# A change to a kernel

A Trainium2 kernel in Tile. Each change is traced through the code before it is run; then its result is given, and at the end why.

## The inputs

From the reference program:

~~~python
D_MODEL = 1024
BATCH = 1
SEQ = 1024
DEPTH = 1
ATT_HEADS = 4
ATT_HEAD_DIM = 64
ATT_Q_WIDTH = ATT_HEADS * 2 * ATT_HEAD_DIM
ATT_V_DIM = 2 * ATT_HEAD_DIM
ATT_V_WIDTH = ATT_HEADS * ATT_V_DIM
ROPE_THETA = 10000.0
Q_BLOCK = 128
SUBLN_EPS = 1e-5
CONV_WIDTH = D_MODEL // 2
CONV_K = 3
N_BRANCHES = 2
IN_SIZES = (ATT_Q_WIDTH, ATT_Q_WIDTH, ATT_V_WIDTH, CONV_WIDTH, CONV_WIDTH, CONV_WIDTH, N_BRANCHES * D_MODEL)
IN_COLS = sum(IN_SIZES)
N_GROUPS = 4
EXPERTS_PER_GROUP = 8
N_EXPERTS = N_GROUPS * EXPERTS_PER_GROUP
TOP_K = 2
EXPERT_FF = D_MODEL // 2
MOE_BLOCK = 128
LN_EPS = 1e-5
DEEPNORM_ALPHA = (2.0 * DEPTH) ** 0.25
DEEPNORM_BETA = (8.0 * DEPTH) ** -0.25
kernel_name = "hybrid_diffattn_shortconv_hmoe_deepnorm"
~~~

The reference program's inputs, by name, type and shape:

~~~text
x: float32 [1, 1024, 1024]
positions: int32 [1, 1024]
w_in: float32 [1, 1024, 5120]
b_gate: float32 [1, 2048]
lambda_q1: float32 [1, 64]
lambda_k1: float32 [1, 64]
lambda_q2: float32 [1, 64]
lambda_k2: float32 [1, 64]
subln_g: float32 [1, 128]
w_o_att: float32 [1, 512, 1024]
conv_w: float32 [1, 3, 512]
w_o_conv: float32 [1, 512, 1024]
w_mix_out: float32 [1, 1024, 1024]
ln1_g: float32 [1, 1024]
ln1_b: float32 [1, 1024]
w_router_group: float32 [1, 1024, 4]
b_router_group: float32 [1, 4]
w_router_expert: float32 [1, 1024, 32]
b_router_expert: float32 [1, 32]
w_exp_gate: float32 [1, 32, 1024, 512]
w_exp_up: float32 [1, 32, 1024, 512]
w_exp_down: float32 [1, 32, 512, 1024]
ln2_g: float32 [1, 1024]
ln2_b: float32 [1, 1024]
~~~

## The kernel

This version passes the check below. Parts that the changes do not touch are left out, as marked.

~~~python
import math
from contextlib import ExitStack
import numpy as np
import concourse.bass as bass
import concourse.tile as tile
from concourse import mybir
from concourse.bass_types import dram_disjoint_views
from concourse.masks import make_identity
from concourse._compat import with_exitstack
F32 = mybir.dt.float32
F32R = mybir.dt.float32r
BF16 = mybir.dt.bfloat16
# ... lines 13 to 16 left out
AX = mybir.AxisListType
PSUM = bass.MemoryType.PSUM
DRAM = bass.MemoryType.DRAM
P = 128
S = 1024
D = 1024
NT = S // P
KD = D // P
DW = D + 2
HEADS = 4
ALPHA = 2.0 ** 0.25
# ... lines 28 to 30 left out
MAGIC = 1.5 * 2.0 ** 23
# ... lines 32 to 35 left out
N_EXP = 32
NR = 40
LIMITS = (32.0, 64.0, 128.0, 160.0, 192.0)
LOT = 16
LOTS = 13
LOT_BITS = 4
# ... lines 42 to 46 left out
SLOT = list(range(RAW_BUFS))
# ... lines 48 to 64 left out
def constants(K):
    nc, tc = K.nc, K.tc
    G, V = nc.gpsimd, nc.vector
    const = K.const
    K.ident = const.tile([P, P], F32, name="ident")
    make_identity(nc, K.ident)
    K.cols = const.tile([P, 48], F32, name="cols")
    K.lam = const.tile([P, 2], F32, name="lam")
    K.epss = const.tile([P, 1], F32, name="epss")
    K.epsc = const.tile([P, 1], F32, name="epsc")
    G.memset(K.epsc, EPS)
    K.one1 = const.tile([P, 1], F32, name="one1")
    K.maskb = const.tile([P, P], BF16, name="maskb")
    K.identb = const.tile([P, P], BF16, name="identb")
    V.tensor_copy(K.identb, K.ident)
    K.ssq = const.tile([P, HEADS, NT], F32, name="ssq")
    K.L = const.tile([P, NT, 40], F32, name="L")
    K.gm = const.tile([P, NT, 8], F32, name="gm")
    K.em = const.tile([P, NT, 8], F32, name="em")
    K.aw = const.tile([P, NT, 2], F32, name="aw")
    K.second = const.tile([P, 256], F32, name="second")
    K.gidx = const.tile([P, 256], I32, name="gidx")
    K.sidx = const.tile([P, 256], I32, name="sidx")
    K.cmax = const.tile([P, 1], I32, name="cmax")
    K.cnt = const.tile([P, 32], I32, name="cnt")
    K.kind = const.tile([P, 32], I32, name="kind")
    dram = K.dram
    K.h_dram = dram.tile([S, DW], F32, name="h_dram")
    K.y_dram = dram.tile([2 * S, D], F32, name="y_dram")
    K.y_views = dram_disjoint_views(K.y_dram, 2 * N_EXP)
    K.g_dram = dram.tile([P, 16, S], F32, name="g_dram")
    K.z_dram = dram.tile([P, 4, S], F32, name="z_dram")
def small_inputs(K, tab, ps):
    nc = K.nc
    V, A, G, T, SY = nc.vector, nc.scalar, nc.gpsimd, nc.tensor, nc.sync
# ... lines 100 to 117 left out
    V.reduce_sum(lsum, lprod, axis=AX.X)
# ... lines 119 to 131 left out
    G.affine_select(mf, mf, pattern=[[-1, P]], compare_op=ALU.is_ge, fill=-3.0e38, base=0, channel_multiplier=1)
# ... lines 133 to 159 left out
def first_part(K, stL, stR):
    nc, tc = K.nc, K.tc
    V, A, G, T, SY = nc.vector, nc.scalar, nc.gpsimd, nc.tensor, nc.sync
# ... lines 163 to 167 left out
    K.qp = K.stM.enter_context(tc.tile_pool(name="qp", bufs=2, side="left", reuse_waits="tile"))
# ... lines 169 to 173 left out
    qkv = sr.enter_context(tc.tile_pool(name="qkv", bufs=1, side="right"))
    ks = [qkv.tile([P, 4, 512], F32, name=f"ks{g}") for g in range(2)]
    vs = qkv.tile([P, NT, 512], F32, name="vs")
    w1 = sr.enter_context(tc.tile_pool(name="w1", bufs=2, side="right"))
    s2 = ExitStack()
    w2 = s2.enter_context(tc.tile_pool(name="w2", bufs=2, side="right"))
    def piece(pool, src, k):
        raw = pool.tile([P, D], F32, name="wr")
        hi = pool.tile([P, D], F32R, name="wh")
        lo = pool.tile([P, D], F32R, name="wl")
        SY.dma_start(raw.rearrange("p (k f) -> p k f", k=k), src.rearrange("(k p) f -> p k f", p=P))
        split(hi, lo, raw)
        return hi.rearrange("p (k f) -> p k f", k=k), lo.rearrange("p (k f) -> p k f", k=k)
    with ExitStack() as st:
        tab = st.enter_context(tc.tile_pool(name="tab", bufs=1, side="right"))
        tmp = st.enter_context(tc.tile_pool(name="tmpB", bufs=2, side="right"))
# ... lines 190 to 194 left out
        def load_x(tb):
            xr = tmp.tile([P, D], F32, name="xr", bufs=3)
            SY.dma_start(xr, x2[tb * P:(tb + 1) * P, :])
            for kg in range(2):
                ps = pst.tile([P, 4, P], F32, name="ps")
                for k in range(4):
                    kk = kg * 4 + k
                    T.transpose(ps[:, k], xr[:, kk * P:(kk + 1) * P], ident)
# ... lines 203 to 206 left out
        pv = pst.tile([P, 4, P], F32, name="ps")
        qt, kt = small_inputs(K, tab, pv.rearrange("p a b -> p (a b)"))
        def rope(dst, ps, tabs, tb, v0):
# ... lines 210 to 212 left out
            sb = sn[:, tb][:, None, :].to_broadcast([P, 4, 32])
            u = tmp.tile([P, 2, 4, 32], F32, name="ropeu")
            V.tensor_mul(o.rearrange("p v (a d) -> p v a d", a=2), t.rearrange("p v (a d) -> p v a d", a=2),
                         ct[:, tb][:, None, None, :].to_broadcast([P, 4, 2, 32]))
            V.tensor_mul(u[:, 0], t[:, :, 32:64], sb)
            V.tensor_mul(u[:, 1], t[:, :, 0:32], sb)
            G.tensor_sub(o[:, :, 0:32], o[:, :, 0:32], u[:, 0])
            G.tensor_add(o[:, :, 32:64], o[:, :, 32:64], u[:, 1])
        for c in range(6):
# ... lines 222 to 224 left out
            for tb in range(NT):
# ... lines 226 to 228 left out
                ts = slice(tb * P, (tb + 1) * P)
                for k in range(KD):
                    T.matmul(ps, xh[:, k, ts], wh[k], start=k == 0, stop=False)
                    T.matmul(ps, xh[:, k, ts], wl[k], start=False, stop=False)
                    T.matmul(ps, xl[:, k, ts], wh[k], start=False, stop=k == KD - 1)
                if c < 2:
                    rope(qs, ps, qt, tb, (c % 2) * 4)
                elif c < 4:
                    rope(ks, ps, kt, tb, (c % 2) * 4)
                else:
                    A.copy(vs[:, tb, (c % 2) * 256:(c % 2) * 256 + 256], ps)
    def load_cols(pool, c0):
        return piece(pool, w_in2[:, c0:c0 + P], KD)
    def proj_T(ps, w, half):
        hi, lo = w
        hs = slice(half * 512, half * 512 + 512)
        for k in range(KD):
            T.matmul(ps, hi[:, k], xh[:, k, hs], start=k == 0, stop=False)
            T.matmul(ps, hi[:, k], xl[:, k, hs], start=False, stop=False)
            T.matmul(ps, lo[:, k], xh[:, k, hs], start=False, stop=k == KD - 1)
    cols = K.cols
    with ExitStack() as st:
        cv = st.enter_context(tc.tile_pool(name="cv", bufs=2, side="right", reuse_waits="tile"))
        pc = st.enter_context(tc.tile_pool(name="pc", bufs=5, space=PSUM, reuse_waits="tile"))
        n = 0
        for c in range(4):
# ... lines 255 to 259 left out
            u = cv.tile([P, S + 2], F32, name="u")
            G.memset(u[:, 0:2], 0.0)
            y = cv.tile([P, S], F32, name="y")
            for half in range(2):
                hs = slice(half * 512, half * 512 + 512)
                pcc = pc.tile([P, 512], F32, name="pc")
                proj_T(pcc, wcc, half)
                A.copy(y[:, hs], pcc)
            for half in range(2):
                hs = slice(half * 512, half * 512 + 512)
                pcx = pc.tile([P, 512], F32, name="pc")
                proj_T(pcx, wcx, half)
                V.tensor_mul(u[:, 2 + half * 512:514 + half * 512], y[:, hs], pcx)
            for half in range(2):
                hs = slice(half * 512, half * 512 + 512)
                b = half * 512
                V.tensor_scalar_mul(y[:, hs], u[:, b:b + 512], cols[:, c:c + 1])
                for j in (1, 2):
                    V.scalar_tensor_tensor(y[:, hs], u[:, b + j:b + j + 512], cols[:, j * 4 + c:j * 4 + c + 1],
                                           y[:, hs], op0=ALU.mult, op1=ALU.add)
                pcb = pc.tile([P, 512], F32, name="pc")
                proj_T(pcb, wcb, half)
                V.tensor_mul(y[:, hs], y[:, hs], pcb)
            SY.dma_start(K.z_dram[:, c], y)
    s2.close()
    K.psg = K.stP.enter_context(tc.tile_pool(name="psg", bufs=2, space=PSUM, reuse_waits="tile"))
    K.ps1 = K.stP.enter_context(tc.tile_pool(name="ps1", bufs=1, space=PSUM, reuse_waits="tile"))
# ... lines 287 to 289 left out
    kq = sr.enter_context(tc.tile_pool(name="kq", bufs=2, side="right", reuse_waits="tile"))
    pp = sr.enter_context(tc.tile_pool(name="pp", bufs=2, side="right", reuse_waits="tile"))
    sm = sr.enter_context(tc.tile_pool(name="sm", bufs=4, side="right", reuse_waits="tile"))
    LO, HI = slice(0, 64), slice(64, 128)
    def prep(h):
        kh = [kq.tile([P, S], F32R, name=f"kh{m}") for m in range(2)]
        kl = kq.tile([P, S], F32R, name="kl")
        qh = [kq.tile([P, S], F32R, name=f"qh{m}") for m in range(2)]
        for src, is_k in ((ks, True), (qs, False)):
            for g in range(2):
                gs = slice(g * 512, g * 512 + 512)
                ps = ps1.tile([P, 512], F32, name="tp")
                for b in range(4):
                    T.transpose(ps[:, b * P:(b + 1) * P], src[g][:, b, h * P:(h + 1) * P], ident)
                for m, (a, b) in enumerate(((LO, HI), (HI, LO))):
                    if is_k:
                        A.copy(kh[m][a, gs], ps[a])
                        V.tensor_sub(kl[a, gs], ps[a], kh[m][a, gs].bitcast(F32))
                        G.tensor_copy(kh[m][b, gs], kh[m][a, gs].bitcast(F32))
                    else:
                        A.copy(qh[m][a, gs], ps[a])
                        V.tensor_sub(qh[m][b, gs], ps[a], qh[m][a, gs].bitcast(F32))
        return [(kh[m], kl[a], qh[m], a) for m, a in enumerate((LO, HI))]
    def scores(maps, i):
# ... lines 314 to 316 left out
        for m in range(2):
            kh, kl, qh, a = maps[m]
            ps = psc.tile([P, S], F32, name="sc")
            for c in range(0, kw, 512):
                n = max(256, min(512, kw - c))
                q = qh[:, i * P:(i + 1) * P]
                T.matmul(ps[:, c:c + n], q, kh[:, c:c + n], start=True, stop=False)
                if c + 512 >= kw:
                    T.matmul(ps[:, i * P:kw], K.identb, K.maskb, start=False, stop=False, skip_group_check=True)
                T.matmul(ps[:, c:c + n], q[a], kl[:, c:c + n], start=False, stop=True)
            nm = sm.tile([P, 1], F32, name="nm")
            V.tensor_reduce(nm, ps[:, 0:kw], axis=AX.X, op=ALU.max, negate=True)
            p = pp.tile([P, S], F32, name=f"p{m}")
            A.activation(p[:, 0:kw], ps[:, 0:kw], AF.Exp, bias=nm, scale=1.0, accum_out=s[:, m:m + 1])
            res.append(p)
        return res, s
    def values(h, i, res, s):
# ... lines 334 to 336 left out
        V.reciprocal(r, s)
        V.tensor_mul(r, r, K.lam)
        A.activation(p0[:, 0:kw], p0[:, 0:kw], AF.Copy, scale=r[:, 0:1])
        V.scalar_tensor_tensor(p0[:, 0:kw], p1[:, 0:kw], r[:, 1:2], p0[:, 0:kw], op0=ALU.mult, op1=ALU.add)
        ct = pp.tile([P, S], F32, name="ct", bufs=1)
        po = ps1.tile([P, 512], F32, name="po")[:, 0:P]
        for g in range(0, i + 1, 4):
            nb = min(4, i + 1 - g)
            ps = ps1.tile([P, 512], F32, name="tp")
            for b in range(nb):
                T.transpose(ps[:, b * P:(b + 1) * P], p0[:, (g + b) * P:(g + b + 1) * P], ident)
            V.tensor_copy(ct[:, g * P:(g + nb) * P], ps[:, 0:nb * P])
            for b in range(nb):
                kb = g + b
                T.matmul(po, ct[:, kb * P:(kb + 1) * P], vs[:, kb, h * P:(h + 1) * P], start=kb == 0, stop=kb == i)
        A.copy(qs[i // 4][:, i % 4, h * P:(h + 1) * P], po)
        junk = kq.tile([P, P], F32, name="junk", bufs=1)
        A.activation(junk, po, AF.Square, accum_out=K.ssq[:, h, i:i + 1])
    def order(h):
        return range(NT) if h + 1 < HEADS else range(NT - 1, -1, -1)
    def head_scale(hs):
        A.activation(K.ssq[:, hs], K.ssq[:, hs], AF.Sqrt, bias=K.epss, scale=1.0 / P)
        V.reciprocal(K.ssq[:, hs], K.ssq[:, hs])
        for h in range(hs.start, hs.stop):
            for g in range(2):
                o = qs[g][:, :, h * P:(h + 1) * P]
                (G if h + 1 < HEADS else V).tensor_mul(o, o, K.ssq[:, h, g * 4:g * 4 + 4][:, :, None]
                                                       .to_broadcast([P, 4, P]))
    gw = {}
    def gates(n):
# ... lines 367 to 369 left out
        ps = psg.tile([P, 512], F32, name="psg")
        proj_T(ps, gw["w"], half)
        t = pp.tile([P, 512], F32, name="gt")
        A.activation(t, ps, AF.Tanh, bias=cols[:, 12 + c:13 + c], scale=0.5)
        SY.dma_start(K.g_dram[:, c, half * 512:half * 512 + 512], t)
# ... lines 375 to 377 left out
    for h in range(HEADS):
        for i in order(h):
            cur = scores(maps, i)
            for _ in range(2 if n < 8 else 1):
# ... lines 382 to 387 left out
            if pend is not None:
# ... lines 389 to 394 left out
    head_scale(slice(0, HEADS - 1))
    values(*pend)
    K.head_scale = head_scale
    K.conv0 = [psg.tile([P, 512], F32, name="psg") for _ in range(2)]
# ... lines 399 to 401 left out
def open_proj(K, stL, w1, piece):
    nc, tc = K.nc, K.tc
    K.mgA = K.stM.enter_context(tc.tile_pool(name="mgA", bufs=4, side="left", reuse_waits="tile"))
    K.m = [K.mgA.tile([P, 2, KD, P], F32R, name="m") for _ in range(4)]
    K.stZ = ExitStack()
    zp = K.stZ.enter_context(tc.tile_pool(name="zp", bufs=1, side="left", reuse_waits="tile"))
    K.zh = zp.tile([P, 4, S], F32R, name="zh")
    K.zl = zp.tile([P, 4, S], F32R, name="zl")
    for c in range(4):
        t = w1.tile([P, S], F32, name="wr")
# ... lines 412 to 414 left out
    K.wo_first = [(hi[:, :, 0:P], lo[:, :, 0:P])]
def out_T(K, ps, w, ah, al):
    hi, lo = w
    for k in range(4):
        for a, wt in ((ah, hi), (al, hi), (ah, lo)):
            for half in range(2):
                hs = slice(half * 512, half * 512 + 512)
                K.nc.tensor.matmul(ps[half], wt[:, k], a[:, k, hs], start=k == 0 and wt is hi and a is ah,
                                   stop=k == 3 and wt is lo)
def projections(K, stR):
    nc, tc = K.nc, K.tc
    V, A, G, T, SY = nc.vector, nc.scalar, nc.gpsimd, nc.tensor, nc.sync
    ident, cols = K.ident, K.cols
    K.tp = K.stZ.enter_context(tc.tile_pool(name="tpD", bufs=4, side="left", reuse_waits="tile"))
    K.wo = K.stZ.enter_context(tc.tile_pool(name="wo", bufs=1, side="left", reuse_waits="tile"))
    K.mgB = K.stM.enter_context(tc.tile_pool(name="mgB", bufs=4, side="right", reuse_waits="tile"))
    K.m += [K.mgB.tile([P, 2, KD, P], F32R, name="m") for _ in range(4)]
    K.wm0 = stR.enter_context(tc.tile_pool(name="wm0", bufs=1, side="right", reuse_waits="tile"))
    with ExitStack() as st:
        op = st.enter_context(tc.tile_pool(name="op", bufs=1, side="right", reuse_waits="tile"))
        oh = op.tile([P, 4, S], F32R, name="oh")
        ol = op.tile([P, 4, S], F32R, name="ol")
# ... lines 437 to 439 left out
        def pair():
            turn[0] += 1
            if turn[0] % 3 == 0:
                return [K.psg.tile([P, 512], F32, name="psg") for _ in range(2)]
            pa = pya.tile([P, S], F32, name="pa")
            return [pa[:, 0:512], pa[:, 512:1024]]
        def load_wo(w, d):
            raw = wo.tile([P, 4, P], F32, name="wor", bufs=2)
            SY.dma_start(raw, w[0][:, d * P:(d + 1) * P].rearrange("(k p) f -> p k f", p=P))
            hi = wo.tile([P, 4, P], F32R, name="woh", bufs=3)
            lo = wo.tile([P, 4, P], F32R, name="wol", bufs=3)
            split_into(nc, hi, lo, raw)
            return hi, lo
        def conv(d):
            t1 = K.tp.tile([P, S], F32, name="t")
            SY.dma_start(t1, K.g_dram[:, 8 + d])
            ps = K.conv0
            if d > 0:
                w = load_wo(K.w_o_conv, d)
                ps = pair()
                out_T(K, ps, w, K.zh, K.zl)
            for half in range(2):
                hs = slice(half * 512, half * 512 + 512)
                V.scalar_tensor_tensor(t1[:, hs], t1[:, hs], 1.0, ps[half], op0=ALU.add, op1=ALU.mult)
            return t1
        def att(d, t1):
            w = load_wo(K.w_o_att, d)
            t0 = K.tp.tile([P, S], F32, name="t")
            SY.dma_start(t0, K.g_dram[:, d])
            pa = pair()
            out_T(K, pa, w, oh, ol)
            for half in range(2):
                hs = slice(half * 512, half * 512 + 512)
                V.scalar_tensor_tensor(t0[:, hs], t0[:, hs], 1.0, pa[half], op0=ALU.add, op1=ALU.mult)
            V.tensor_add(t0, t0, t1)
            for tb in range(NT):
                ts = slice(tb * P, (tb + 1) * P)
                m = K.m[tb]
                A.activation(m[:, 0, d], t0[:, ts], AF.Copy, scale=0.5)
                V.scalar_tensor_tensor(m[:, 1, d], t0[:, ts], 0.5, m[:, 0, d].bitcast(F32), op0=ALU.mult,
                                       op1=ALU.subtract)
        for h in range(HEADS):
            if h == HEADS - 1:
                K.head_scale(slice(h, h + 1))
            for g in range(2):
                gs = slice(g * 512, g * 512 + 512)
                ps = K.ps1.tile([P, 512], F32, name=("tp", "po")[g])
                for b in range(4):
                    T.transpose(ps[:, b * P:(b + 1) * P], K.qs[g][:, b, h * P:(h + 1) * P], ident)
                A.activation(oh[:, h, gs], ps, AF.Copy, scale=cols[:, 28:29])
                V.scalar_tensor_tensor(ol[:, h, gs], ps, cols[:, 28:29], oh[:, h, gs].bitcast(F32),
                                       op0=ALU.mult, op1=ALU.subtract)
        t1 = conv(0)
        for d in range(8):
            nxt = conv(d + 1) if d + 1 < 8 else None
            att(d, t1)
            t1 = nxt
    K.stZ.close()
def mixing(K, stL, stR):
    nc, tc = K.nc, K.tc
    V, A, G, T, SY = nc.vector, nc.scalar, nc.gpsimd, nc.tensor, nc.sync
    ident = K.ident
    rp = stR.enter_context(tc.tile_pool(name="rp", bufs=1, side="right", reuse_waits="tile"))
    st = ExitStack()
    pm = st.enter_context(tc.tile_pool(name="pm", bufs=2, space=PSUM, reuse_waits="tile"))
    rps = st.enter_context(tc.tile_pool(name="rps", bufs=1, space=PSUM, reuse_waits="tile"))
    wm1 = stR.enter_context(tc.tile_pool(name="wm1", bufs=1, side="right", reuse_waits="tile"))
    wm = []
    for k in range(KD):
        raw = K.wm0.tile([P, D], F32, name="wmr", bufs=2)
        SY.dma_start(raw, K.w_mix[0][k * P:(k + 1) * P, :])
        pool = K.wm0 if k < 2 else wm1
        hi = pool.tile([P, D], F32R, name=f"wmh{k}")
        lo = pool.tile([P, D], F32R, name=f"wml{k}")
        split_into(nc, hi, lo, raw)
        wm.append((hi, lo))
    lg = rp.tile([P, D], F32, name="lg")
    SY.dma_start(lg, K.ln1_g.to_broadcast([P, D]))
    lb = rp.tile([P, D], F32, name="lb")
    SY.dma_start(lb, K.ln1_b.to_broadcast([P, D]))
    wr = rp.tile([P, KD, NR], F32, name="wr")
    G.memset(wr, 0.0)
    SY.dma_start(wr[:, :, 0:4], K.w_rg[0].rearrange("(k p) c -> p k c", p=P))
    SY.dma_start(wr[:, :, 8:40], K.w_re[0].rearrange("(k p) c -> p k c", p=P))
    rb = rp.tile([P, 40], F32, name="rb")
    G.memset(rb, -3.0e38)
    SY.dma_start(rb[:, 0:4], K.b_rg.to_broadcast([P, 4]))
    SY.dma_start(rb[:, 8:40], K.b_re.to_broadcast([P, 32]))
    pb = rps.tile([P, P], F32, name="pl")
    for k in range(KD):
        bb = rp.tile([P, P], F32, name="bb", bufs=2)
        V.tensor_copy(bb, K.cols[:, 40 + k:41 + k].to_broadcast([P, P]))
        T.matmul(pb[:, 0:NR], bb, wr[:, k], start=k == 0, stop=k == KD - 1)
    V.tensor_add(rb, rb, pb[:, 0:40])
    V.tensor_mul(wr[:, :, 0:40], wr[:, :, 0:40], K.cols[:, 32:40][:, :, None].to_broadcast([P, KD, 40]))
    io = rp.tile([P, P], F32, name="io")
# ... lines 536 to 543 stand in the diff
    ids = rp.tile([P, NT, 2], F32, name="ids")
    G.iota(ids, pattern=[[P, NT], [S, 2]], base=-4095, channel_multiplier=1, allow_small_or_imprecise_dtypes=True)
    trf = rp.tile([P, P], F32, name="trf")
    G.memset(trf, 1.0)
    G.affine_select(trf, trf, pattern=[[1, P]], compare_op=ALU.is_gt, fill=0.0, base=0, channel_multiplier=-1)
    tri = rp.tile([P, P], BF16, name="tri")
    V.tensor_copy(tri, trf)
    one = rp.tile([P, P], BF16, name="one")
    G.memset(one, 1.0)
    acc = rp.tile([P, 32], BF16, name="acc")
    G.memset(acc, 0.0)
    tab2 = rps.tile([P, 256], F32, name="tabp")
    def product(tbs):
        pss = [pm.tile([P, D], F32, name="pm") for _ in tbs]
        for k in range(KD):
            hi, lo = wm[k]
            for tb, ps in zip(tbs, pss):
                mh, ml = K.m[tb][:, 0], K.m[tb][:, 1]
                for i, (a, w) in enumerate(((mh, hi), (mh, lo), (ml, hi))):
                    for half in range(2):
                        hs = slice(half * 512, half * 512 + 512)
                        T.matmul(ps[:, hs], a[:, k], w[:, hs], start=k == 0 and i == 0,
                                 stop=k == KD - 1 and i == 2)
        return pss
    def norm(tb, ps):
        ts = slice(tb * P, (tb + 1) * P)
        xr = rp.tile([P, D], F32, name="xr", bufs=2)
# ... lines 571 to 590 stand in the diff
        A.activation(xr, r, AF.Square, accum_out=mu[:, 2:3])
        A.activation(mu[:, 3:4], mu[:, 2:3], AF.Sqrt, bias=K.epsc, scale=1.0 / D)
        V.reciprocal(mu[:, 3:4], mu[:, 3:4])
# ... lines 594 to 604 stand in the diff
        V.scalar_tensor_tensor(L, pl[:, 0:40], rstd, rb, op0=ALU.mult, op1=ALU.add)
# ... lines 606 to 611 stand in the diff
        V.tensor_mul(sel, L[:, 8:40].rearrange("p (g e) -> p g e", g=4), oh[:, :, None].to_broadcast([P, 4, 8]))
        es = t([8], F32, "es")
        V.reduce_sum(es, sel.rearrange("p g e -> p e g"), axis=AX.X)
# ... lines 615 to 620 stand in the diff
        V.tensor_tensor(E, io[:, 0:32][:, None, :].to_broadcast([P, 2, 32]),
                        ef[:, :, None].to_broadcast([P, 2, 32]), op=ALU.is_equal)
        sb = t([32], BF16, "sb")
        V.tensor_add(sb, E[:, 0], E[:, 1])
# ... lines 625 to 654 stand in the diff
        load_raw(K, len(K.RAW) - 1)
# ... lines 656 to 707 stand in the diff
        s = (K.w_eg[0], K.w_eu[0])[j % 2][e, (j // 2) * 512:(j // 2) * 512 + 512]
    else:
        s = K.w_ed[0][e, (j - 4) * 256:(j - 3) * 256]
    return s.rearrange("(k p) f -> p k f", p=P)
def piece_view(t, p):
    return t.rearrange("p (k f) -> p k f", k=4 if p % 6 < 4 else 2)
def load_raw(K, p):
    K.nc.sync.dma_start(piece_view(K.RAW[SLOT[p]][:, 0:2048], p), src_piece(K, ORDER[p // 6], p % 6))
def load_next(K, p):
    if p in NEXT:
        load_raw(K, NEXT[p])
def experts(K):
    nc, tc = K.nc, K.tc
    V, A, G, T, SY = nc.vector, nc.scalar, nc.gpsimd, nc.tensor, nc.sync
    ident = K.ident
    h_dram, y_dram = K.h_dram, K.y_dram
    gidx, sidx, cnt = K.gidx, K.sidx, K.cnt
    E = N_EXP
    NP = 6 * E
    view = piece_view
    def split(hi, lo, raw):
        split_into(nc, hi, lo, raw)
    def gcol(e, b=0):
        return gidx[:, b * E + ORDER[e]:b * E + ORDER[e] + 1]
    def scol(e, b=0):
        return sidx[:, b * E + ORDER[e]:b * E + ORDER[e] + 1]
    def weight(w, xs, second):
        V.scalar_tensor_tensor(w, xs[:, D + 1:DW], second, xs[:, D:D + 1], op0=ALU.mult, op1=ALU.add)
    def wcol(e, b=0):
        w = ep.tile([P, 1], F32, name=f"w{b}")
        weight(w, (XS, XS2)[b][e % X_BUFS], K.second[:, b * E + ORDER[e]:b * E + ORDER[e] + 1])
        return w
    def gather(xs, gi):
        G.indirect_dma_start(out=xs, out_offset=None, in_=h_dram,
                             in_offset=bass.IndirectOffsetOnAxis(ap=gi, axis=0),
                             bounds_check=S - 1, oob_is_err=False)
    def scatter(y, si, out=y_dram):
        G.indirect_dma_start(out=out, out_offset=bass.IndirectOffsetOnAxis(ap=si, axis=0), in_=y,
                             in_offset=None, bounds_check=2 * S - 1, oob_is_err=False)
    def mm(ps, xt, kx, w, first, last, n=4, fs=slice(0, 512)):
        xh, xl = xt
        hi, lo = w
        for k in range(n):
            T.matmul(ps, xh[:, kx + k], hi[:, k, fs], start=first and k == 0, stop=False)
            T.matmul(ps, xh[:, kx + k], lo[:, k, fs], start=False, stop=False)
            T.matmul(ps, xl[:, kx + k], hi[:, k, fs], start=False, stop=last and k == n - 1)
    with ExitStack() as st:
        rawC = K.stM.enter_context(tc.tile_pool(name="rawC", bufs=1, side="right", reuse_waits="tile"))
        rawB = K.stM.enter_context(tc.tile_pool(name="rawB", bufs=1, side="left", reuse_waits="tile"))
        xs = [rawB.tile([P, DW], F32, name=f"xs{i}") for i in range(2 * X_BUFS - 2)]
        for t in xs:
            G.memset(t, 0.0)
        for i, pool in enumerate([rawB] * RAW_B + [rawC] * RAW_C):
            K.RAW.append(pool.tile([P, 2048], F32, name=f"raw{RAW_A + i}"))
        rows = [K.RAW[i][:, c * D:c * D + D] for i in range(RAW_ROWS) for c in range(2)]
        G.memset(K.RAW[0][:, 2048:2 * DW], 0.0)
        XS, XS2 = xs[0::2] + [K.RAW[0][:, 0:DW]], xs[1::2] + [K.RAW[0][:, DW:2 * DW]]
        Y, yr = rows[2:5], rows[5]
        wp = st.enter_context(tc.tile_pool(name="wexp", bufs=1, side="left", reuse_waits="tile"))
        ep = st.enter_context(tc.tile_pool(name="ep", bufs=2, side="left", reuse_waits="tile"))
        pac = st.enter_context(tc.tile_pool(name="pac", bufs=1, space=PSUM, reuse_waits="tile"))
        ptp = st.enter_context(tc.tile_pool(name="ptp", bufs=3, space=PSUM, reuse_waits="tile"))
        RAW = K.RAW
        WS = [(wp.tile([P, 1024], F32R, name=f"whi{i}"), wp.tile([P, 1024], F32R, name=f"wlo{i}"))
              for i in range(W_BUFS)]
        XF = wp.tile([P, KD, P], F32, name="xf")
        XT = (wp.tile([P, KD, P], F32R, name="xh"), wp.tile([P, KD, P], F32R, name="xl"))
        XF2 = wp.tile([P, KD, P], F32, name="xf2")
        class Halves:
            def __init__(self, e):
                self.e, self.n, self.res = e, 0, []
            def fill(self, used):
                while self.n < min(used + W_BUFS, 10):
                    j, c = 1 + self.n // 2, self.n % 2
                    raw = RAW[SLOT[6 * self.e + j]]
                    hi, lo = WS[self.n % W_BUFS]
                    split(hi, lo, raw[:, c * 1024:c * 1024 + 1024])
                    k = 2 if j < 4 else 1
                    self.res.append((hi.rearrange("p (k f) -> p k f", k=k), lo.rearrange("p (k f) -> p k f", k=k)))
                    self.n += 1
        def x_tr(g):
            pt = ptp.tile([P, 4, P], F32, name="ptp")
            xs = XS[x_tr.e % X_BUFS]
            for k in range(4):
                T.transpose(pt[:, k], xs[:, (g * 4 + k) * P:(g * 4 + k + 1) * P], ident)
            return pt
        def x_put(pt, g):
            gs = slice(g * 4, g * 4 + 4)
            A.copy(XT[0][:, gs], pt)
            A.copy(XF[:, gs], pt)
            V.tensor_sub(XT[1][:, gs], pt, XT[0][:, gs].bitcast(F32))
        class NextX:
            def __init__(self, e):
                self.e, self.pt = e + 1, []
            def tr(self):
                if self.e < E:
                    x_tr.e = self.e
                    self.pt.append(x_tr(len(self.pt)))
            def put(self):
                for g, pt in enumerate(self.pt):
                    x_put(pt, g)
        def bank(i):
            return pac.tile([P, 512], F32, name=f"acc{i}")
# ... lines 811 to 820 left out
        def lot_cases(e):
            for case in tc.Switch({t: lots[e] for t in (mybir.EngineType.Pool, mybir.EngineType.SP)}, 1 << LOT_BITS):
                n = (min(case, LOTS - 1) + 1) * LOT if case + 1 < LOTS else 2 * P
                with tc.manual_schedule():
                    yield min(n, P), max(n - P, 0)
        class Rows:
            def __init__(self, e, xf, c0, m, yb):
                self.yb = yb
                self.raw = [view(RAW[SLOT[6 * e + j]][:, 0:2048], j) for j in range(6)]
                self.x = [xf[:, k, c0:c0 + m] for k in range(KD)]
                self.m, self.gu = m, [None, None]
            def gate_up(self, j, f):
# ... lines 833 to 835 left out
                for k in range(4):
                    for q in range(P // m):
                        w = self.raw[2 * j + (1 if q * m < 64 else 0)]
                        fs = HALF[f if m == 64 else q % 2]
                        T.matmul(self.gu[f][q * m:q * m + m, 0:256], self.x[j * 4 + k], w[:, k, fs],
# ... lines 841 to 844 left out
            def end(self):
                self.s = ep.tile([64, 512], F32, name="sr", bufs=1)
                self.h = ep.tile([P, 4, 64], F32, name="hr", bufs=1)[:, :, 0:self.m]
                for f in range(self.m // 32):
                    self.gate_up(1, f)
                    fs = HALF[f]
                    A.activation(self.s[:, fs], self.gu[f][64:128, 0:256], AF.Silu)
                    V.tensor_mul(self.s[:, fs], self.s[:, fs], self.gu[f][0:64, 0:256])
            def h_tr(self, fs):
                for f in fs:
                    pt = ptp.tile([P, 4, P], F32, name="ptp")
                    for k in range(2):
                        T.transpose(pt[:, k, 0:64], self.s[:, (f * 2 + k) * P:(f * 2 + k + 1) * P], ident[0:64, 0:64])
                    if self.m == 64:
                        V.tensor_copy(self.h[:, f * 2:f * 2 + 2], pt[:, 0:2, 0:64])
                    else:
                        V.tensor_copy(self.h.rearrange("p (f k) t -> p f k t", f=2),
                                      pt[:, 0:2, 0:64].rearrange("p k (f t) -> p f k t", f=2))
            def down(self, j):
# ... lines 864 to 867 left out
                for k in range(2):
                    for c in range(P // m):
                        T.matmul(self.yp[c * m:c * m + m, 0:n], self.h[:, j * 2 + k],
                                 self.raw[4 + j][:, k, c * n:c * n + n], start=j == 0 and k == 0,
                                 stop=j == 1 and k == 1)
            def put(self, y, xs, wt, r):
                m = self.m
                n = 8 * m
                for c in range(P // m):
                    cs = slice(c * n, c * n + n)
                    V.scalar_tensor_tensor(y[r:r + m, cs], self.yp[c * m:c * m + m, 0:n], wt[r:r + m],
                                           xs[r:r + m, cs], op0=ALU.mult, op1=ALU.add)
        HALF = (slice(0, 256), slice(256, 512))
        def small_arm(e, m):
# ... lines 882 to 884 left out
            last = m // 32 - 1
            with tc.manual_schedule():
# ... lines 887 to 892 left out
                r.h_tr(range(last))
                nx.tr()
                r.h_tr(range(last, last + 1))
# ... lines 896 to 901 left out
        def arm(e, more):
# ... lines 903 to 905 left out
            nr, last = sum(more), len(more) - 1
            def load(j):
                load_next(K, p0 + j)
            with tc.manual_schedule():
                g, u = bank(0), [bank(1), bank(2)]
                w = Halves(e)
                raw = view(RAW[SLOT[p0]][:, 0:2048], 0)
                w.fill(0)
                for k in range(4):
                    T.matmul(g, XF[:, k], raw[:, k], start=k == 0, stop=False)
# ... lines 916 to 924 left out
                A.activation(s, g, AF.Silu)
# ... lines 926 to 931 left out
                def h_tr(f):
                    pt = ptp.tile([P, 4, P], F32, name="ptp")
                    for k in range(2):
                        T.transpose(pt[:, k], s[:, (f * 2 + k) * P:(f * 2 + k + 1) * P], ident)
                    return pt
                def h_put(pt, f):
                    fs = slice(f * 2, f * 2 + 2)
                    A.copy(hh[:, fs], pt[:, 0:2])
                    V.tensor_sub(hl[:, fs], pt[:, 0:2], hh[:, fs].bitcast(F32))
# ... lines 941 to 944 left out
                def down(k):
                    for c in range(2):
                        mm(yp[c], (hh, hl), k, w.res[6 + k], k == 0, k == 3, n=1,
                           fs=slice(c * 512, c * 512 + 512))
                    w.fill(7 + k)
                def finish():
                    y, w = Y[e % Y_BUFS], wcol(e)
                    for c in range(2):
                        cs = slice(c * 512, c * 512 + 512)
                        V.scalar_tensor_tensor(y[:, cs], yp[c], w, XS[e % X_BUFS][:, cs], op0=ALU.mult,
                                               op1=ALU.add)
# ... lines 956 to 971 left out
                else:
                    for g in range(2):
                        pt = ptp.tile([P, 4, P], F32, name="ptp")
                        for k in range(4):
                            T.transpose(pt[:, k, 0:nr], XS2[e % X_BUFS][0:nr, (g * 4 + k) * P:(g * 4 + k + 1) * P],
                                        ident[0:nr, 0:nr])
                        A.copy(XF2[:, g * 4:g * 4 + 4, 0:nr], pt[:, :, 0:nr])
# ... lines 979 to 983 left out
                    for i, r in enumerate(rest):
                        r.begin()
                        if i == last:
# ... lines 987 to 989 left out
                        if i == last:
# ... lines 991 to 1002 left out
                        for j in range(2):
                            r.down(j)
                            if i == last:
                                load(4 + j)
                        r.put(yr, XS2[e % X_BUFS], w1, sum(more[:i]))
        kinds, lots = {}, {}
        def load_kind(e):
            v = nc.values_load(K.kind[0:1, ORDER[e]:ORDER[e] + 1], min_val=0,
                               max_val=(len(BLOCKS) << LOT_BITS) - 1)
            kinds[e] = v >> LOT_BITS
            lots[e] = v & ((1 << LOT_BITS) - 1)
# ... lines 1014 to 1024 left out
        for e in range(E):
            if e == E - 1:
                combine_first(K, e, [XS[i][:, 0:D] for i in range(X_BUFS) if i != e % X_BUFS])
            if 0 < e < E - X_BUFS + 1:
# ... lines 1029 to 1040 left out
    nmax = nc.values_load(K.cmax[0:1, 0:1], min_val=0, max_val=S)
    with tc.If(nmax > 2 * P, preferred_fallthrough_block=False):
        with ExitStack() as st:
            wp = st.enter_context(tc.tile_pool(name="wmany", bufs=1))
            pgu = st.enter_context(tc.tile_pool(name="pguM", bufs=1, space=PSUM, reuse_waits="tile"))
            ptp = st.enter_context(tc.tile_pool(name="ptpM", bufs=2, space=PSUM, reuse_waits="tile"))
            py = st.enter_context(tc.tile_pool(name="pyM", bufs=2, space=PSUM, reuse_waits="tile"))
            xs = wp.tile([P, DW], F32, name="xs")
            G.memset(xs, 0.0)
            def block(e, i):
# ... lines 1051 to 1053 left out
                G.tensor_copy(gi, gidx[:, bass.ds(col, 1)])
                G.tensor_copy(si, sidx[:, bass.ds(col, 1)])
                wi = wp.tile([P, 1], F32, name="wi", bufs=2)
                G.tensor_copy(wi, K.second[:, bass.ds(col, 1)])
# ... lines 1058 to 1060 left out
                for g in range(2):
                    ps = ptp.tile([P, 4, P], F32, name="ptp")
                    for k in range(4):
                        T.transpose(ps[:, k], xs[:, (g * 4 + k) * P:(g * 4 + k + 1) * P], ident)
                    split(xt[0][:, g * 4:g * 4 + 4], xt[1][:, g * 4:g * 4 + 4], ps)
                y = wp.tile([P, D], F32, name="y", bufs=1)
# ... lines 1067 to 1069 left out
                for j in range(6):
                    raw = K.spare[j % 2]
# ... lines 1072 to 1090 left out
                for c in range(2):
                    cs = slice(c * 512, c * 512 + 512)
# ... lines 1093 to 1099 left out
def combine_first(K, e, free):
    SY = K.nc.sync
# ... lines 1102 to 1104 left out
    K.spare = [K.RAW[i] for i in order[NT:NT + 2]]
    K.yrow = rows[0:2 * NT]
    K.lg2, K.lb2 = free
# ... lines 1108 to 1110 left out
def combine(K):
    nc, tc = K.nc, K.tc
    V, A, SY = nc.vector, nc.scalar, nc.sync
    with ExitStack() as st:
        fp = st.enter_context(tc.tile_pool(name="fp", bufs=3, side="right", reuse_waits="tile"))
        lg, lb = K.lg2, K.lb2
        for tb in range(NT):
# ... lines 1118 to 1120 left out
        def total(tb):
            hr, y1 = K.yrow[2 * tb:2 * tb + 2]
            mu = fp.tile([P, 4], F32, name="mu")
# ... lines 1124 to 1128 left out
        def norm(tb, hr, mu):
            V.reciprocal(mu[:, 3:4], mu[:, 3:4])
            V.scalar_tensor_tensor(hr, hr, mu[:, 1:2], lg, op0=ALU.subtract, op1=ALU.mult)
            V.scalar_tensor_tensor(hr, hr, mu[:, 3:4], lb, op0=ALU.mult, op1=ALU.add)
            SY.dma_start(K.out[0, tb * P:(tb + 1) * P, :], hr)
# ... lines 1134 to 1141 left out
def block_kernel(ctx: ExitStack, tc: tile.TileContext, x, positions, w_in, b_gate, lq1, lk1, lq2, lk2, subln_g,
                 w_o_att, conv_w, w_o_conv, w_mix, ln1_g, ln1_b, w_rg, b_rg, w_re, b_re, w_eg, w_eu, w_ed,
                 ln2_g, ln2_b, out):
    K = Ctx()
# ... lines 1146 to 1148 left out
    K.nc = tc.nc
    K.const = ctx.enter_context(tc.tile_pool(name="const", bufs=1, side="left"))
    K.dram = ctx.enter_context(tc.tile_pool(name="dram", bufs=1, space=DRAM))
    constants(K)
    K.stM = ctx.enter_context(ExitStack())
    K.stP = ExitStack()
# ... lines 1155 to 1180 left out
~~~

## The check

Each version is built for the chip and then run in the instruction-level simulator with its race detector on. The run must end, and the outputs must be finite and agree with the reference within bounds. A version can fail by a data race, a semaphore race, a deadlock, NaN or inf, wrong values, a read of memory that it has not written, or a refusal by the build. The simulator fills memory that was never written with NaN and refuses most reads of bytes that still belong to an earlier tile. Tile gives a tile its slot at its first write; tiles of one tag take their slots in the order in which the code first writes them, while other ready work may be reordered; a deadlock over slots is found when the kernel is built.

## Change 1, to the kernel above

~~~diff
--- before.py
+++ after.py
@@ -536,8 +536,6 @@
     G.iota(io, pattern=[[1, P]], base=0, channel_multiplier=0, allow_small_or_imprecise_dtypes=True)
     thr = rp.tile([P, 7], F32, name="thr")
     G.iota(thr, pattern=[[P, 7]], base=P, channel_multiplier=0, allow_small_or_imprecise_dtypes=True)
-    lot = rp.tile([P, LOTS - 1], F32, name="lot")
-    G.iota(lot, pattern=[[LOT, LOTS - 1]], base=LOT, channel_multiplier=0, allow_small_or_imprecise_dtypes=True)
     lim = rp.tile([P, len(LIMITS)], F32, name="lim")
     for i, n in enumerate(LIMITS):
         G.memset(lim[:, i:i + 1], n)
@@ -571,20 +569,23 @@
         SY.dma_start(xr, K.x[0][ts, :])
         r = rp.tile([P, D], F32, name="r", bufs=2)
         mu = rp.tile([P, 4], F32, name="mu", bufs=2)
+        last = tb == NT - 1
         V.scalar_tensor_tensor(r, xr, ALPHA, ps, op0=ALU.mult, op1=ALU.add, accum_out=mu[:, 0:1])
         V.tensor_scalar_mul(mu[:, 1:2], mu[:, 0:1], -1.0 / D)
-        V.tensor_scalar_add(r, r, mu[:, 1:2])
+        if last:
+            V.tensor_scalar_add(r[:, 0:512], r[:, 0:512], mu[:, 1:2])
+            A.activation(r[:, 512:D], r[:, 512:D], AF.Identity, bias=mu[:, 1:2])
+        else:
+            V.tensor_scalar_add(r, r, mu[:, 1:2])
         ht = rp.tile([P, KD, P], F32, name="ht")
-        if tb == NT - 1:
-            pt = pm.tile([P, D], F32, name="pm").rearrange("p (g k t) -> p g k t", g=2, k=4)
-            pts = [pt[:, 0], pt[:, 1]]
-        else:
-            pts = [None, None]
         for g in range(2):
-            ps = pts[g] if pts[g] is not None else rps.tile([P, 4, P], F32, name="rtp")
+            if last and g:
+                ps = pm.tile([P, D], F32, name="pm")[:, 0:512].rearrange("p (k t) -> p k t", k=4)
+            else:
+                ps = rps.tile([P, 4, P], F32, name="rtp")
             for k in range(4):
                 T.transpose(ps[:, k], r[:, (g * 4 + k) * P:(g * 4 + k + 1) * P], ident)
-            if tb == NT - 1 and g == 0:
+            if last and g == 0:
                 V.tensor_copy(ht[:, g * 4:g * 4 + 4], ps)
             else:
                 A.copy(ht[:, g * 4:g * 4 + 4], ps)
@@ -594,11 +595,16 @@
         pl = rps.tile([P, P], F32, name="pl")
         for k in range(KD):
             T.matmul(pl[:, 0:NR], ht[:, k], wr[:, k], start=k == 0, stop=k == KD - 1)
-        route(tb, pl, mu[:, 3:4])
-        V.scalar_tensor_tensor(xr, r, mu[:, 3:4], lg, op0=ALU.mult, op1=ALU.mult)
-        V.tensor_add(xr, xr, lb)
-        G.dma_start(K.h_dram[ts, 0:D], xr)
-    def route(tb, pl, rstd):
+        def store():
+            V.scalar_tensor_tensor(xr, r, mu[:, 3:4], lg, op0=ALU.mult, op1=ALU.mult)
+            V.tensor_add(xr, xr, lb)
+            G.dma_start(K.h_dram[ts, 0:D], xr)
+        if last:
+            store()
+        route(tb, pl, mu[:, 3:4], dispatch() if last else iter(()))
+        if not last:
+            store()
+    def route(tb, pl, rstd, side):
         L, gm, em = K.L[:, tb], K.gm[:, tb], K.em[:, tb]
         def t(shape, dt, name, bufs=2):
             return rp.tile([P] + shape, dt, name=name, bufs=bufs)
@@ -606,6 +612,7 @@
         V.max(gm, L[:, 0:8])
         gi = t([8], U32, "gi")
         V.max_index(gi, gm, L[:, 0:8])
+        next(side, None)
         oh = t([4], F32, "ohg")
         V.tensor_tensor(oh, io[:, 0:4], gi[:, 0:1].to_broadcast([P, 4]), op=ALU.is_equal)
         sel = t([4, 8], F32, "sel")
@@ -615,6 +622,7 @@
         V.max(em, es)
         ei = t([8], U32, "ei")
         V.max_index(ei, em, es)
+        next(side, None)
         ef = t([2], F32, "ef")
         V.scalar_tensor_tensor(ef, gi[:, 0:1].to_broadcast([P, 2]), 8.0, ei[:, 0:2], op0=ALU.mult, op1=ALU.add)
         E = t([2, 32], F32, "E")
@@ -625,30 +633,76 @@
         pr = rps.tile([P, 32], F32, name="pr")
         T.matmul(pr, one, acc, start=True, stop=False)
         T.matmul(pr, tri, sb, start=False, stop=True)
+        V.tensor_add(acc, acc, sb)
+        next(side, None)
         er = t([2, 32], F32, "er")
         V.tensor_mul(er, E, pr[:, None, :].to_broadcast([P, 2, 32]))
         rk = t([2], F32, "rk")
         V.reduce_sum(rk, er, axis=AX.X)
+        next(side, None)
+        V.tensor_mul(E, E, ids[:, tb][:, :, None].to_broadcast([P, 2, 32]))
         ge = t([2, 7], F32, "ge")
         V.tensor_tensor(ge, rk[:, :, None].to_broadcast([P, 2, 7]), thr[:, None, :].to_broadcast([P, 2, 7]),
                         op=ALU.is_ge)
+        next(side, None)
         gg = t([2], F32, "gg")
         V.reduce_sum(gg, ge, axis=AX.X)
+        next(side, None)
         V.scalar_tensor_tensor(rk, gg, -float(P), rk, op0=ALU.mult, op1=ALU.add)
+        next(side, None)
         R = t([2, P], F32R, "R", 1)
         V.tensor_tensor(R, io[:, 0:P][:, None, :].to_broadcast([P, 2, P]), rk[:, :, None].to_broadcast([P, 2, P]),
                         op=ALU.is_equal)
         og = t([2, 8], F32, "og")
         V.tensor_tensor(og, io[:, 0:8][:, None, :].to_broadcast([P, 2, 8]), gg[:, :, None].to_broadcast([P, 2, 8]),
                         op=ALU.is_equal)
-        V.tensor_mul(E, E, ids[:, tb][:, :, None].to_broadcast([P, 2, 32]))
         W = t([2, 8, 32], F32R, "W", 1)
         for c in range(2):
             V.tensor_mul(W[:, c], og[:, c][:, :, None].to_broadcast([P, 8, 32]),
                          E[:, c][:, None, :].to_broadcast([P, 8, 32]))
             T.matmul(tab2, R[:, c], W[:, c].rearrange("p g e -> p (g e)"),
                      start=tb == 0 and c == 0, stop=tb == NT - 1 and c == 1)
-        V.tensor_add(acc, acc, sb)
+        for _ in side:
+            pass
+    def dispatch():
+        aw = K.aw
+        ge = rp.tile([P, NT, 4], F32, name="wge")
+        gs = rp.tile([P, NT], F32, name="wgs")
+        es = rp.tile([P, NT], F32, name="wes")
+        V.tensor_sub(ge, K.L[:, :, 0:4], K.gm[:, :, 0:1].to_broadcast([P, NT, 4]))
+        A.activation(ge, ge, AF.Exp)
+        yield
+        V.tensor_sub(aw, K.em[:, :, 0:2], K.em[:, :, 0:1].to_broadcast([P, NT, 2]))
+        A.activation(aw, aw, AF.Exp)
+        A.activation(K.one1, K.epsc, AF.Silu)
+        yield
+        pc = K.pc = rps.tile([P, P], F32, name="pl")[:, 0:32]
+        T.matmul(pc, one, acc, start=True, stop=True)
+        V.reduce_sum(gs, ge, axis=AX.X)
+        V.reduce_sum(es, aw, axis=AX.X)
+        yield
+        lots = rp.tile([P, 32], F32, name="lots")
+        V.tensor_scalar(lots, pc, -0.5 * (LOT + 1), 1.0 / LOT, op0=ALU.add, op1=ALU.mult)
+        yield
+        V.tensor_scalar(lots, lots, MAGIC, MAGIC, op0=ALU.add, op1=ALU.max)
+        V.tensor_mul(es, es, gs)
+        yield
+        V.tensor_scalar(lots, lots, -MAGIC, float(LOTS - 1), op0=ALU.add, op1=ALU.min)
+        V.reciprocal(es, es)
+        yield
+        V.tensor_sub(aw[:, :, 1], aw[:, :, 1], aw[:, :, 0])
+        V.scalar_tensor_tensor(aw, aw, 2.0 / ALPHA, es[:, :, None].to_broadcast([P, NT, 2]), op0=ALU.mult,
+                               op1=ALU.mult)
+        SY.dma_start(K.h_dram.rearrange("(t p) d -> p t d", p=P)[:, :, D:DW], aw)
+        yield
+        n = lim.shape[-1]
+        kf = rp.tile([P, 32, n], F32, name="kf")
+        ks = rp.tile([P, 32], F32, name="ks")
+        V.tensor_tensor(kf, pc[:, :, None].to_broadcast([P, 32, n]), lim[:, None, :].to_broadcast([P, 32, n]),
+                        op=ALU.is_gt)
+        V.reduce_sum(ks, kf, axis=AX.X)
+        V.scalar_tensor_tensor(ks, ks, float(1 << LOT_BITS), lots, op0=ALU.mult, op1=ALU.add)
+        V.tensor_copy(K.kind, ks)
     K.RAW = []
     def raw(pool, name):
         K.RAW.append(pool.tile([P, 2 * DW if name == "raw" else 2048], F32, name=name))
@@ -656,52 +710,28 @@
     raw(K.stM.enter_context(tc.tile_pool(name="rawX", bufs=1, side="left", reuse_waits="tile")), "raw")
     for _ in range(2):
         raw(K.qp, "qs")
-    for tbs in ((0, 1), (2,), (3,), (4,), (5,), (6,), (7,)):
+    for tbs in ((0, 1), (2,), (3,), (4,), (5,), (6,)):
         pss = product(tbs)
         for tb, ps in zip(tbs, pss):
             norm(tb, ps)
         for tb in tbs:
             raw((K.mgA, K.mgB)[tb // 4], "m")
-    free = rp.tile([P, D], F32, name="r", bufs=2)
-    sf = free[:, 0:256]
-    for cs in (slice(0, 32), slice(32, 256)):
-        V.tensor_scalar_add(sf[:, cs], tab2[:, cs], 4095.0)
-        V.tensor_scalar(K.second[:, cs], sf[:, cs], float(S), None, op0=ALU.is_ge)
-        V.scalar_tensor_tensor(K.gidx[:, cs], K.second[:, cs], -float(S), sf[:, cs], op0=ALU.mult, op1=ALU.add)
-        V.tensor_copy(K.sidx[:, cs], sf[:, cs])
-        if cs.start == 0:
-            pc = rps.tile([P, 32], F32, name="pr")
-            T.matmul(pc, one, acc, start=True, stop=True)
-            for table, bounds, n0 in ((None, lot, 256), (K.kind, lim, 640)):
-                n = bounds.shape[-1]
-                kf = free[:, n0:n0 + 32 * n].rearrange("p (e n) -> p e n", e=32)
-                V.tensor_tensor(kf, pc[:, :, None].to_broadcast([P, 32, n]), bounds[:, None, :].to_broadcast([P, 32, n]),
-                                op=ALU.is_gt)
-                ks = rp.tile([P, 32], F32, name=f"ks{n}")
-                V.reduce_sum(ks, kf, axis=AX.X)
-                if table is K.kind:
-                    V.scalar_tensor_tensor(ks, ks, float(1 << LOT_BITS), lots, op0=ALU.mult, op1=ALU.add)
-                    V.tensor_copy(K.kind, ks)
-                lots = ks
-    V.tensor_copy(K.cnt, pc)
-    cm = rp.tile([P, 1], F32, name="cm")
-    V.reduce_max(cm, pc, axis=AX.X)
-    V.tensor_copy(K.cmax, cm)
-    ge = rp.tile([P, NT, 4], F32, name="wge")
-    gs = rp.tile([P, NT], F32, name="wgs")
-    es = rp.tile([P, NT], F32, name="wes")
-    aw = K.aw
-    V.tensor_sub(ge, K.L[:, :, 0:4], K.gm[:, :, 0:1].to_broadcast([P, NT, 4]))
-    V.tensor_sub(aw, K.em[:, :, 0:2], K.em[:, :, 0:1].to_broadcast([P, NT, 2]))
-    A.activation(ge, ge, AF.Exp)
-    A.activation(aw, aw, AF.Exp)
-    V.reduce_sum(gs, ge, axis=AX.X)
-    V.reduce_sum(es, aw, axis=AX.X)
-    V.tensor_mul(es, es, gs)
-    V.reciprocal(es, es)
-    V.tensor_sub(aw[:, :, 1], aw[:, :, 1], aw[:, :, 0])
-    V.scalar_tensor_tensor(aw, aw, 2.0 / ALPHA, es[:, :, None].to_broadcast([P, NT, 2]), op0=ALU.mult, op1=ALU.mult)
-    SY.dma_start(K.h_dram.rearrange("(t p) d -> p t d", p=P)[:, :, D:DW], aw)
+    ps, = product((NT - 1,))
+    sf = rp.tile([P, 256], F32, name="sf")
+    with tc.manual_schedule():
+        A.activation(K.one1, K.epsc, AF.Sqrt)
+        raw(K.mgB, "m")
+        norm(NT - 1, ps)
+        pc = K.pc
+        for cs in (slice(0, 64), slice(64, 256)):
+            V.tensor_scalar_add(sf[:, cs], tab2[:, cs], 4095.0)
+            V.tensor_scalar(K.second[:, cs], sf[:, cs], float(S), None, op0=ALU.is_ge)
+            V.scalar_tensor_tensor(K.gidx[:, cs], K.second[:, cs], -float(S), sf[:, cs], op0=ALU.mult, op1=ALU.add)
+            V.tensor_copy(K.sidx[:, cs], sf[:, cs])
+        V.tensor_copy(K.cnt, pc)
+        cm = rp.tile([P, 1], F32, name="cm")
+        V.reduce_max(cm, pc, axis=AX.X)
+        V.tensor_copy(K.cmax, cm)
     st.close()
 def src_piece(K, e, j):
     if j < 4:
~~~

### Trace

1. Hunks in order, without judgement.
   - 536: the `lot` tile and its iota go.
   - 571: the last token tile (tb = 7) centres `r` in two halves, one on V and one on A. Its second transpose group uses half of a `pm` tile and its first uses `rtp`; before, both sat in one `pm` tile.
   - 594: the final scaling and h_dram write become `store()`, placed ahead of `route` for tb 7. `route` gains a generator, `side`.
   - 606 to 633: `next(side, None)` calls go in; `acc += sb` and `E *= ids` move earlier; `dispatch()` is new, with tiles `wge, wgs, wes, lots, kf, ks` and a PSUM tile under tag `pl`.
   - 656: tb 7 leaves the loop and runs under `tc.manual_schedule()` with its `raw` load first; `sf` becomes its own tile; the table slices become 0:64 and 64:256.

2. Generator trips. `dispatch` has seven yields, so eight segments. `route` calls `next` after gi, after ei, after the acc add, after rk, after ge, after gg and after the rk update: seven calls. `for _ in side: pass` runs the eighth, which writes `K.kind`. For tb 0 to 6, `iter(())` gives the default and nothing is issued. `dispatch` is defined after `norm` and `route`, but before the loop that calls them.

3. Does each segment read finished values? Segment 1 reads `K.L[:, :, 0:4]` and `K.gm`; tb 7's `L` and `V.max(gm, ...)` stand above the first `next`. Segment 2 reads `K.em`, written by `V.max(em, es)` just above the second. Segment 3 multiplies `one` by `acc` right after `V.tensor_add(acc, acc, sb)`, so the counts include tb 7. The names `ge` and `es` occur both in `route` and in `dispatch`, but the tags are `wge`/`wes` against `ge`/`es`, so no slot is shared.

4. Moved updates. Both pr matmuls stand before the acc add, so the rank still uses the earlier tiles' counts; V waits for T through the tracked write-after-read. `E` is multiplied by `ids` after `V.tensor_mul(er, E, pr...)` has read the 0/1 form, and `W` reads the multiplied form later. On tb 0, 3 and 7 alike the values equal the old ones.

5. Lot arithmetic. The old value counted thresholds 16, 32, ..., 192 below pc. The new one rounds (pc - 8.5)/16 through MAGIC. pc = 0: -0.53 rounds to -1, and `max` MAGIC gives 0. pc = 1 gives 0. pc = 16: 0.469 gives 0. pc = 17: 0.531 gives 1. pc = 192: 11.47 gives 11, matching the eleven thresholds 16 to 176 below it; 193: 11.53 gives 12. 1024: 63.47 gives 63, and `min` 12 applies. No integer lands on a tie. MAGIC plus a small integer is exact in fp32. `ks*16 + lots` is the old packing.

6. PSUM. `pm` takes 2 x 2 banks; `rtp`, `pl`, `pr` and `tabp` take one each: eight in all. Could `pc` under `pl` wait for ever? The earlier `pl` was last read by the `L` line, before segment 3, so the slot is free by then. `pc` is read until `reduce_max`, and no later `pl` is allocated. Are two engines on one bank unordered? The pc bank is written by T once and read by V only; tab2 has its own bank. The Trainium skill warns that engines on one bank and quadrant collide, and here tile dependencies order each pair.

7. `pm` on the last trip: product((7,)) holds one slot; the extra tile takes the one tb 6 held, whose only reader was norm(6)'s first V line. Only 512 columns are written by the four transposes, and `A.copy` reads exactly those 512. No unwritten byte is read there.

8. The `r` split: V writes columns 0:512, A writes 512:1024 with bias `mu[:, 1:2]`, written just before. The transposes and Square follow both. `AF.Identity` with a per-partition bias in SBUF is legal on ScalarE, and both halves come to r + bias.

9. `store()` early: it needs `mu[:, 3:4]`, whose reciprocal stands above, and overwrites `xr` after Square wrote it as scratch. `r` is not changed by `route`. The h_dram columns 0:D and the aw columns D:DW are disjoint, so the SY and G writes need no mutual order.

10. `aw` chain: the sum over `aw` goes to `es` (segment 3) before `aw[:, :, 1] -= aw[:, :, 0]` (segment 7); `es *= gs`, reciprocal, scale. Same formula as removed.

11. `raw(K.mgB, "m")` before norm: its load takes K.m[7]'s slot. K.m[7] is last read by product((7,)), issued above, so for its slot the SP DMA waits on T. The next SP entry, the xr load, waits for tb 5's slot. No instruction that T or tb 5 needs is behind it on SP, so no cycle. The index `len(K.RAW) - 1` is the same as before.

12. Manual order for V, A, T, G: each wait points to an instruction earlier in the text, including tag reuse (`ht`, `R`, `W`, `rtp`, `pr`). No circle is found. How `manual_schedule` works at top level is not printed; arms inside the Switch use it, also with pool tiles first written inside.

13. `K.one1` is overwritten by dummy Sqrt and Silu of `epsc`, which is memset in `constants`. Is a value in one1 needed later? Its other uses are in left-out lines; none of the printed later lines reads it. This stays open, without evidence of a reader.

14. Space, bytes per partition, with 32-byte padding. const 6688; qp 16384; mgA and mgB 65536; rawX 8224: 96832. wm0 24576 and wm1 49152: 170560. rp: fixed tables 12384; xr, r, mu, ht 20544; route tags 5184; dispatch 1088; sf 1024; cm 32: 40256. Total 210816, against about 208 KiB: about 2,000 left. The earlier version was 1600 less. Any further live pool would have to be in unprinted lines.

15. Tail: `sf` is written before each read, slices cover 0:256, `K.cnt` and `K.cmax` read `pc` before `st.close()`. `K.second`, `gidx` and `sidx` keep their formulas.

16. Weighing: no fault follows from the printed lines. The riskiest new access is `pc` in the reused `pl` bank, closed by the `L` line preceding segment 3 in program order. The remaining doubts are the roughly 2,000 bytes of room and hidden readers of one1. The forecast is a pass.

Verdict before the run: it passes the check (chance of passing: 80 in 100).

### Result

The version passed the check.

## Why change 1 passed

A near version produced NaN or inf:

~~~text
NonfiniteError: y_dram_86 has 3072 nan elements, 2.34375%
~~~

From that version to this one:

~~~diff
--- before.py
+++ after.py
@@ -683,10 +683,10 @@
         yield
         lots = rp.tile([P, 32], F32, name="lots")
-        V.tensor_scalar(lots, pc, 1.0 / LOT, MAGIC - 0.5 - 0.5 / LOT, op0=ALU.mult, op1=ALU.add)
+        V.tensor_scalar(lots, pc, -0.5 * (LOT + 1), 1.0 / LOT, op0=ALU.add, op1=ALU.mult)
         yield
-        V.tensor_scalar(lots, lots, -MAGIC, 0.0, op0=ALU.add, op1=ALU.max)
+        V.tensor_scalar(lots, lots, MAGIC, MAGIC, op0=ALU.add, op1=ALU.max)
         V.tensor_mul(es, es, gs)
         yield
-        V.tensor_scalar_min(lots, lots, float(LOTS - 1))
+        V.tensor_scalar(lots, lots, -MAGIC, float(LOTS - 1), op0=ALU.add, op1=ALU.min)
         V.reciprocal(es, es)
         yield
~~~

The fragile place is the new lot count. The removed code compared `pc` with thresholds 16 to 192. `dispatch` instead rounds through `MAGIC`, and fp32 numbers near 1.5 * 2^23 are spaced 1 apart.

The kept line `V.tensor_scalar(lots, pc, -0.5 * (LOT + 1), 1.0 / LOT, ...)` computes (pc - 8.5)/16 exactly, before `MAGIC` is added. So there is one rounding and no integer ties: 16 gives 0, 17 gives 1, 192 gives 11, 193 gives 12.

The near version folds the offset into the immediate `MAGIC - 0.5 - 0.5 / LOT`, that is `MAGIC` - 0.53125. The Trainium skill's VectorE pages state that an instruction immediate is fp32, so it becomes `MAGIC` - 1. A count of 17 then gives 1.0625 - 1, which rounds to 0: a 16-row lot for 17 tokens. Counts 17 to 24 all get 0; 33 gets 1 instead of 2.

`lot_cases` turns that number into rows, `(min(case, LOTS - 1) + 1) * LOT`. Too few rows likely leave `y_dram` rows unscattered, and the simulator's NaN fill shows. The message fits: 3072 elements are three rows of 1024, and 2.34375% is 3/128, three rows of a 128-row read. Which experts were short is not printed, and the lines that use the row count in the scatter are left out.

On a chip. No chip run of this version is shown, and a pass in the simulator leaves that open.

The trace in hindsight. The forecast was right. Step 5 decided it: it evaluated the rounding at 0, 1, 16, 17, 192, 193 and 1024, noted that "No integer lands on a tie", and those values recount correctly. It did not ask whether the constants survive as fp32 immediates, which is where the near version fails; -8.5 and 1/16 do.

Step 14's sums recount to 210816 bytes, leaving about 2,000. The pass settles the open doubts over room and over the order inside `manual_schedule` for this build and simulator run. For `K.one1` in step 13 it shows that no reader pushed the outputs out of bounds. Steps 13 and 14 rested partly on left-out lines.

To carry over. When a compare-and-count is replaced by rounding through a large fp32 constant, check that each immediate is itself exact in fp32, and evaluate the boundary counts with the immediate as stored; a fraction folded into 1.5 * 2^23 is lost.
